# A change to a kernel

A Trainium2 kernel in raw Bass. Each change is traced through the code before it is run; then its result is given, and at the end why.

## The inputs

From the reference program:

~~~python
D_MODEL = 2048
BATCH = 1
SEQ = 512
DEPTH = 2
N_MEM = 256
Q_BLOCK = 128
RMS_EPS = 1e-6
NEG_INF = -1e30
MAX_POS_OFFSET = 1024
S5_WIDTH = 1024
S5_GROUP = 16
S5_GROUPS = S5_WIDTH // S5_GROUP
S5_STATE = 64
S5_DT_MIN = 1e-3
S5_DT_MAX = 1e-1
FOX_HEADS = 8
FOX_HEAD_DIM = 128
FOX_WIDTH = FOX_HEADS * FOX_HEAD_DIM
FOX_FORGET_BIAS = 2.0
MEM_HEADS = 4
MEM_HEAD_DIM = 128
MEM_WIDTH = MEM_HEADS * MEM_HEAD_DIM
MLA_HEADS = 8
MLA_Q_RANK = 512
MLA_KV_RANK = 512
MLA_NOPE = 128
MLA_ROPE = 64
MLA_V = 128
MLA_WIDTH = MLA_HEADS * MLA_V
ROPE_THETA = 10000.0
NSA_HEADS = 8
NSA_KV_GROUPS = 2
NSA_HEAD_DIM = 128
NSA_WIDTH = NSA_HEADS * NSA_HEAD_DIM
NSA_KV = NSA_KV_GROUPS * NSA_HEAD_DIM
NSA_CMP_LEN = 32
NSA_CMP_STRIDE = 16
NSA_CMP_HIDDEN = 256
NSA_SLC_BLOCK = 64
NSA_SLC_TOPK = 16
NSA_WINDOW = 512
FORCE_SCORE = 1e6
T5_BUCKETS = 32
T5_MAX_DIST = 1024
N_EVEN = (DEPTH + 1) // 2
N_ODD = DEPTH // 2
EVEN_IN = sum(EVEN_SPLITS)
ODD_IN = sum(ODD_SPLITS)
~~~

The reference program's inputs, by name, type and shape:

~~~text
x: float32 [1, 512, 2048]
mem: float32 [1, 256, 2048]
positions: int32 [1, 512]
norm_g: float32 [2, 2048]
mem_norm_g: float32 [2048]
final_norm_g: float32 [2048]
t5_table: float32 [32, 8]
w_out: float32 [2, 2560, 2048]
mem_w_kv: float32 [2, 2048, 1024]
even_w_in: float32 [1, 2048, 7176]
s5_lam_re: float32 [1, 64, 64]
s5_lam_im: float32 [1, 64, 64]
s5_log_dt: float32 [1, 64]
s5_b_re: float32 [1, 64, 64, 16]
s5_b_im: float32 [1, 64, 64, 16]
s5_c_re: float32 [1, 64, 16, 64]
s5_c_im: float32 [1, 64, 16, 64]
s5_d: float32 [1, 64, 16]
s5_w_glu: float32 [1, 1024, 1024]
fox_b_f: float32 [1, 8]
odd_w_in: float32 [1, 2048, 6744]
mla_g_cq: float32 [1, 512]
mla_g_ckv: float32 [1, 512]
mla_w_uq: float32 [1, 512, 1536]
mla_w_ukv: float32 [1, 512, 2048]
nsa_cmp_pe: float32 [1, 2, 32, 128]
nsa_cmp_w1: float32 [1, 2, 4096, 256]
nsa_cmp_w2: float32 [1, 2, 256, 128]
~~~

## The kernel

This version passes the check below. Parts that the changes do not touch are left out, as marked.

~~~python
import numpy as np
import math
from contextlib import ExitStack
import concourse.bass as bass
from concourse import mybir
F32 = mybir.dt.float32
F32R = mybir.dt.float32r
I32 = mybir.dt.int32
BF16 = mybir.dt.bfloat16
ACT = mybir.ActivationFunctionType
ALU = mybir.AluOpType
AX = mybir.AxisListType.X
ds = bass.ds
P = 128
D = 2048
T = 512
# ... lines 17 to 41 left out
def build(nc, a):
    x, mem = a["x"][0], a["mem"][0]
    out = a["out"][0]
    with ExitStack() as ctx:
        def sb(name, shape, dt=F32):
            return ctx.enter_context(nc.sbuf_tensor(name, shape, dt))
        def sem(name):
            return ctx.enter_context(nc.semaphore(name))
# ... lines 50 to 61 left out
        A = sb("A", [P, 40, T], F32R)
        stage = sb("stage", [P, 4, COLS])
        with nc.sbuf_tensor("S", [P, 16384], F32, side="right") as S:
            pass
        S_rounded = ctx.enter_context(nc.sbuf_tensor("S_rounded", [P, 16384], F32R, side="right"))
# ... lines 67 to 74 left out
        fast_sum, fast_act, fast_dve, fast_fin = sem("fast_sum"), sem("fast_act"), sem("fast_dve"), sem("fast_fin")
        w_hi = sem("w_hi")
        w_lo = sem("w_lo")
        slot_used = sem("slot_used")
        banks_free = sem("banks_free")
# ... lines 80 to 85 stand in the diff
        const_ok = sem("const_ok")
        gains_first = sem("gains_first")
        gnat = S[0:4 * KD, 16256:16384]
        rows_in = [sem(f"rows_in{t}") for t in range(4)]
        MEM_PIECES = [slice(0, 256), slice(256, 512), slice(512, 1024), slice(1024, 1536), slice(1536, 2048)]
# ... lines 91 to 110 left out
        def job(name, w, k_tiles, chunks, cols=COLS, nf=4, mode="F", n=T, hi=0, lo=16, to_stage=True, parts=None, turned=(), spc=None, pair=False):
            spc = spc or k_tiles // 2
            j = dict(name=name, w=w.rearrange("(k p) n -> p k n", p=P), spc=spc, chunks=chunks, cols=cols,
# ... lines 114 to 121 left out
            j["more_slots"] = PAIR_SLOTS - 2 * spc if pair else 0
            j["more_banks"] = PAIR_READS - 2 * nf if pair else 0
            j["more_done"] = PAIR_PRODUCTS - 2 * (nf - 1) if pair else 0
            count["slot"] += spc * chunks + j["more_slots"]
# ... lines 126 to 138 left out
        E2 = job("E2", w_even[:, 5120:5128], KD, 1, cols=8, nf=1, spc=1)
        last_free[:] = banks_of_e1
        GLU = job("GLU", a["s5_w_glu"][0], 8, 2, hi=32, lo=8, to_stage=False)
# ... lines 142 to 145 left out
        FAST = dict(slot0=count["slot"], stored0=count["stored"])
# ... lines 147 to 164 left out
        def sp_slot(sp, j, c, s, n, q, rounds, early, part0):
            if not early:
                sp.wait_ge(w_lo, n - 3)
            if j is O1L and s < RAW:
                sp.wait_ge(w_lo, O1L["slot0"])
# ... lines 170 to 187 left out
        def act_slot(act, j, n, q, rounds, early):
            halves = 0
            if isinstance(n, int):
                pairs = list(range(O1["slot0"] + O1["spc"], O1["slot0"] + 2 * O1["spc"])) + list(range(O2["slot0"], O2["slot0"] + O2["spc"]))
                halves = len([m for m in pairs if m <= n and m % RAW == n % RAW])
                halves -= len([m for m in range(FAST["slot0"], O1L["slot0"]) if m <= n and m % RAW == n % RAW])
            added = added_slots()
            if isinstance(n, int) and n in added:
                k = added.index(n)
                act.wait_ge(w_added[k % 2], 16 * (k // 2 + 1) + added_before(n))
            else:
                skipped = len([m for m in added if m < (n if isinstance(n, int) else j["slot0"]) and m % RAW == q])
                act.wait_ge(w_loaded[q], rounds * 16 + 16 * (1 + halves - skipped))
            if not early:
                act.wait_ge(slot_used, n - 3)
            if j is E2:
                nc.scalar.activation(gate_split(q, 0), gate_raw(q), ACT.Copy).then_inc(w_hi, 1)
                return
            nc.scalar.activation(wsp[:, q, 0, :, 0:j["cols"]], wraw[:, q, :, 0:j["cols"]], ACT.Copy).then_inc(w_hi, 1)
# ... lines 207 to 213 left out
        def pe_part(pe, j, c, s, n, q, free, bank, m0, m1, waits=True):
            turned = j["mode"] == "T" or (isinstance(c, int) and c in j["turned"])
            nf = j["nf"]
            for m in range(m0, m1):
                kk, f, i = m // (3 * nf), m // 3 % nf, m % 3
                if s == j["spc"] - 1 or (s == 0 and (j is OUT0A or j is OUT1A)):
# ... lines 220 to 234 left out
                if turned:
                    lhs = A[:, tile, o + f * P:o + f * P + P]
                    rhs = wsp[:, q, wp, kk, :]
                    dst = PS[:, bank + f, :]
                else:
                    lhs = wsp[:, q, wp, kk, f * P:f * P + min(P, j["cols"])]
                    rhs = A[:, tile, o:o + j["n"]]
                    dst = PS[0:min(P, j["cols"]), bank + f, 0:j["n"]]
                mm = nc.tensor.matmul(dst, lhs, rhs, start=(s == 0 and kk == 0 and i == 0),
                                      stop=(s == j["spc"] - 1 and kk == 1 and i == 2))
                if s == j["spc"] - 1 and kk == 1 and i == 2 and f < nf - 1:
                    mm.then_inc(bank_done, 1)
                if m == 6 * nf - 1:
                    mm.then_inc(slot_used, 1)
        def pe_slot(pe, j, c, s, n, q, free, bank=0):
            pe_part(pe, j, c, s, n, q, free, bank, 0, 6 * j["nf"])
        def chunk_slots(j, c):
            for s in range(j["spc"]):
                base = j["slot0"] + s
                if isinstance(c, int):
                    n = base + c * j["spc"] + (j["more_slots"] if c == 3 else 0)
                    yield s, n, n % RAW, n // RAW, n < RAW
                else:
                    assert j["spc"] % RAW == 0
                    yield s, c * j["spc"] + base, base % RAW, c * (j["spc"] // RAW) + base // RAW, False
# ... lines 260 to 262 left out
        def pe_free(j, c):
# ... lines 264 to 272 left out
            if j is GLU and c == 1:
                free[0] = E2["bank0"] + 1
            return free, second
        def pe_rows_last(pe, j, c, held, midway=None):
# ... lines 277 to 279 left out
            for f in range(4):
                for s, n, q, r, early in slots[-held:]:
                    if f == 0:
                        pe.wait_ge(w_lo, n + 1)
                    if f == 3 and s == j["spc"] - 1 and midway:
                        midway()
                    for m in range(6):
                        kk, i = m // 3, m % 3
                        wp, ap = ((0, j["hi"]), (0, j["lo"]), (1, j["hi"]))[i]
                        mm = nc.tensor.matmul(PS[:, 4 + f, :], A[:, ap + 2 * s + kk, f * P:f * P + P], wsp[:, q, wp, kk, :], start=False,
                                              stop=(s == j["spc"] - 1 and m == 5))
                    if f == 3:
                        mm.then_inc(slot_used, 1)
# ... lines 293 to 301 left out
        def pe_forget_gates(pe):
# ... lines 303 to 307 left out
            for kt in order:
                first, last = kt == order[0], kt == order[-1]
                for low in ((False, True) if first else (True, False)):
                    rows, ap = (8, E2["lo"]) if low else (16, E2["hi"])
# ... lines 312 to 315 left out
            mm.then_inc(slot_used, 1)
# ... lines 317 to 325 left out
        def dve_evac_rows(dve, j):
# ... lines 327 to 330 left out
            for f in range(4):
                dve.wait_ge(*((bank_done, j["done0"] + f + 1) if f < 3 else (slot_used, j["slot0"] + j["spc"])))
                dve.wait_ge(row_scales, 3)
                nc.vector.tensor_tensor(stage[:, f, 0:NMEM], PS[:, f, 0:NMEM], memB, ALU.mult).then_inc(banks_free, 1)
        def act_evac_cols(act, j):
            act.wait_ge(stored, 16 * j["stored0"])
            act.wait_ge(rows_ok, 1)
            for f in range(2):
                act.wait_ge(*((bank_done, j["done0"] + 1) if f < 1 else (slot_used, j["slot0"] + j["spc"])))
                nc.scalar.activation(stage[:, f, :], PS[:, f, :], ACT.Copy, scale=memR[:, f:f + 1]).then_inc(banks_free, 1)
            act_store(act, j, 0)
        def act_evac(act, j, c, func=ACT.Copy, scale=1.0):
            if not (isinstance(c, int) and c * 1 + j["stored0"] == 0):
                act.wait_ge(stored, c * 16 + j["stored0"] * 16)
            for f in range(j["nf"]):
                if f < j["nf"] - 1:
                    act.wait_ge(bank_done, c * (j["nf"] - 1) + (j["done0"] + f + 1))
                else:
                    act.wait_ge(slot_used, c * j["spc"] + (j["slot0"] + j["spc"]))
                n = j["n"] if j["mode"] == "F" else COLS
                rows, bank = (16, 4) if j is E2 else (min(P, j["cols"]), 6 if j is O2 else f)
                nc.scalar.activation(stage[0:rows, f, 0:n], PS[0:rows, bank, 0:n], func, scale=scale).then_inc(banks_free, 1)
# ... lines 353 to 361 left out
        def store_rows(j, c):
# ... lines 363 to 367 left out
            rows = lambda v: v.rearrange("(f p) t -> p f t", p=P)
# ... lines 369 to 449 left out
        def act_scale(act, v, t, cs):
            o, i, r = scaled_rows(v, t, cs)
            nc.scalar.activation(o, i, ACT.Copy, scale=r).then_inc(scale_act, 1)
# ... lines 453 to 468 left out
        def act_first(act, kk):
            j, (_, n, q, r, early) = plan[0], first_slots(plan[0])[0]
            act.wait_ge(w_loaded[q], 16)
            nc.scalar.activation(wsp[:, q, 0, kk, :], wraw[:, q, kk, :], ACT.Copy).then_inc(*((first_hi, 1) if kk == 0 else (w_hi, 1)))
# ... lines 473 to 550 left out
        def dve_tile(dve, v, k):
# ... lines 552 to 555 left out
            if k == 8 and v["k"] == 1:
                dve.wait_ge(slot_used, E0["slot0"])
# ... lines 558 to 560 left out
        def pe_tile(pe, v, k):
# ... lines 562 to 571 left out
            rows = scaled if v["k"] == 2 else hrows
# ... lines 573 to 626 left out
        def act_half_tile(act, v, h, k):
            bank, cs = half_bank(h, k)
            act.wait_ge(half_pe, 2 * h + k // 2 + 1)
            nc.scalar.activation(normed(v, k, False)[:, 256 * h:256 * h + 256], PS[:, bank, cs], ACT.Copy, scale=gcol[:, v["g"], k:k + 1]).then_inc(half_hi, 1)
# ... lines 631 to 636 left out
        def pe_half_slot(pe, j, s, h, kk):
# ... lines 638 to 648 left out
            if h == 1 and kk == 1:
                mm.then_inc(slot_used, 1)
# ... lines 651 to 877 left out
        def act_prep(act, s):
            if s == 5:
                act.wait_ge(prepT, 1)
                nc.scalar.activation(prm, PS[:, 4, 0:256].rearrange("p (k j) -> p k j", k=8), ACT.Copy).then_inc(prepE, 1)
            if s == 7:
                act.wait_ge(prepT, 2)
                for i in range(2):
                    for h in range(2):
                        for e in range(2):
                            src = PS[e * 64:e * 64 + 64, 4 + 2 * i + h, :].rearrange("p (j k c) -> p j k c", j=16, k=2)[:, :, e, :]
                            nc.scalar.activation(ct[e * 64:e * 64 + 64, i, 16 * h:16 * h + 16, :], src, ACT.Copy).then_inc(prepE, 1)
# ... lines 889 to 1106 left out
        def act_kt(act, m):
# ... lines 1108 to 1110 left out
            nc.scalar.activation(KT, PS[:, 7, 0:128], ACT.Copy).then_inc(kt_ev, 1)
# ... lines 1112 to 1114 left out
        def act_u(act, m):
            act.wait_ge(u_in, 32 * (m + 1))
            act.wait_ge(*((set_pe, 3 * m - 1) if m else (cprime, 7)))
            nc.scalar.activation(Ug.rearrange("p g (s c) -> p s g c", s=8), Un.rearrange("p s (g c) -> p s g c", g=4), ACT.Copy).then_inc(set_ev, 1)
        def act_set(act, m):
# ... lines 1120 to 1122 left out
            for i in range(2):
                nc.scalar.activation(WT[:, i], PS[:, 4 + i, :].rearrange("p (j q) -> p j q", j=4), ACT.Copy).then_inc(set_ev, 1)
# ... lines 1125 to 1127 left out
            nc.scalar.activation(US.rearrange("p (e k) n -> p k e n", e=2), PS[:, 6, :].rearrange("p (k e n) -> p k e n", k=4, e=2), ACT.Copy).then_inc(set_ev, 1)
# ... lines 1129 to 1137 left out
        def act_x(act, m):
# ... lines 1139 to 1141 left out
            nc.scalar.activation(BU, PS[:, 4, :].rearrange("p (i j n) -> p i j n", i=2, j=4), ACT.Copy).then_inc(x_ev, 1)
# ... lines 1143 to 1154 left out
        def act_y(act, m):
# ... lines 1156 to 1158 left out
            nc.scalar.activation(Yn.rearrange("p t (j c) -> p j t c", j=4), PS[:, 7, :].rearrange("p (j t c) -> p j t c", j=4, t=8),
                                 ACT.Copy).then_inc(yn_ev, 1)
# ... lines 1161 to 1167 left out
        def act_yt(act, m):
# ... lines 1169 to 1171 left out
            for late in range(2):
                src = PS[64 - 64 * late:128 - 64 * late, 4, :].rearrange("p (u e n) -> p u e n", u=4, e=2)
                nc.scalar.activation(yT.rearrange("p e n (u b) -> p b u e n", b=2)[:, late], src, ACT.Copy).then_inc(y_ev, 1)
# ... lines 1175 to 1229 left out
        def act_z(act, s):
# ... lines 1231 to 1238 left out
            if s in (6, 7):
# ... lines 1240 to 1242 left out
                nc.scalar.activation(A[:, 32 + k:36 + k, :], zS[:, k:k + 4, :], ACT.Copy).then_inc(zhi_ok, 1)
        def dve_z(dve, i):
            dve.wait_ge(gates_half, 1)
            for k in (2 * i, 2 * i + 1):
                dve.wait_ge(zhi_ok, 1 + k // 4)
                nc.vector.tensor_tensor(A[:, 8 + k, :], zS[:, k, :], A[:, 32 + k, :].bitcast(F32), ALU.subtract).then_inc(zlo_ok, 1)
# ... lines 1249 to 1252 left out
        def act_glu(act, c):
            for f in range(4):
                k = 4 * c + f
                act.wait_ge(*((bank_done, GLU["done0"] + 3 * c + f + 1) if f < 3 else (slot_used, GLU["slot0"] + 4 * (c + 1))))
# ... lines 1257 to 1259 left out
        def dve_glu(dve, c):
            for f in range(4):
                k = 4 * c + f
                dve.wait_ge(banks_free, GLU["bank0"] + k + 1)
# ... lines 1264 to 1269 left out
                nc.vector.tensor_copy(A[:, k, :], yvS[k % 2]).then_inc(mixs, 1)
                dve.wait_ge(mixs, 3 * k + 2)
                nc.vector.tensor_tensor(A[:, KM + k, :], yvS[k % 2], A[:, k, :].bitcast(F32), ALU.subtract).then_inc(mixs, 1)
# ... lines 1273 to 1309 left out
        X_BLOCK = {"P6": (1, 0), "P1": (0, 0), "P7": (0, 1)}
# ... lines 1311 to 1358 left out
        def act_x_high(act, j, i, p):
            if (i, p) in X_AFTER:
                act.wait_ge(slot_used, j["slot0"] + j["spc"] + X_AFTER[i, p])
            act.wait_ge(comb, comb_at(j, "s%d" % (5 - i), p))
            nc.scalar.activation(x_sum(i, False, p), x_temp(i, p), ACT.Copy).then_inc(comb_hi, 1)
# ... lines 1364 to 1391 left out
        def x_tile(j, product, kt, low):
            if product in X_BLOCK:
                rows, half = X_BLOCK[product]
# ... lines 1395 to 1397 left out
        def pe_pair(pe, j):
            for i, product, s, n, q, r in pair_slots(j):
# ... lines 1400 to 1414 left out
                mm.then_inc(slot_used, 1)
# ... lines 1416 to 1455 left out
        def act_half_high(act, product):
            i = HALF_OF[product]
            for p in range(2):
# ... lines 1459 to 1463 left out
                nc.scalar.activation(half_sum(product, False, p), half_temp(i, p), ACT.Copy).then_inc(comb_hi, 1)
# ... lines 1465 to 1506 left out
        def sp_fast(sp, e):
            for s in range(2):
                if e:
                    sp.wait_ge(w_lo, fast_slot(e - 1, "P2", s) + 1)
                else:
                    sp.wait_ge(w_lo, max(n for n in range(FAST["slot0"] - RAW, FAST["slot0"]) if n % RAW == 2 + s) + 1)
                sp_fast_load(sp, e, 0, 0, 1, s)
            for s in range(2):
                if e:
                    sp.wait_ge(w_lo, fast_slot(e - 1, "P7", s) + 1)
                else:
                    sp.wait_ge(w_lo, max(n for n in range(FAST["slot0"] - RAW, FAST["slot0"]) if n % RAW == s) + 1)
# ... lines 1519 to 1571 left out
        def fast_done(eng, e, product):
            eng.wait_ge(slot_used, fast_slot(e, product, 1) + 1)
        def act_fast_first(act, e):
# ... lines 1575 to 1577 left out
            nc.scalar.activation(fast_acc, fast_product(e, "P5"), ACT.Copy).then_inc(fast_act, 1)
        def act_fast_cross(act, e):
            fast_done(act, e, "P1")
            act.wait_ge(stored, 16 * (FAST["stored0"] + e))
            nc.scalar.activation(fast_out(0, 1), fast_product(e, "P1"), ACT.Copy).then_inc(fast_act, 1)
        def act_fast_finish(act, e):
            cc_ = FAST_CHUNKS[e][0]
            act.wait_ge(fast_dve, FAST_READS * (e + 1))
            if cc_ in (2, 3, 7):
                nc.scalar.activation(stage[:, :, :], stage[:, :, :], ACT.Copy, scale=INV_SQ).then_inc(fast_fin, 1)
# ... lines 1588 to 1639 left out
        def act_fast(act, e):
            for i in range(14):
# ... lines 1642 to 1660 left out
                act.wait_ge(slot_used, n - 3)
                nc.scalar.activation(fast_split(n % RAW, 0), fast_raw(FAST_RAW[product], s), ACT.Copy).then_inc(w_hi, 1)
# ... lines 1663 to 1679 left out
        def fast_moving(product, kt, low):
            if product in X_BLOCK:
                rows, half = X_BLOCK[product]
                return A[:, (16 if low else 0) + 8 * half + kt, 256 * rows:256 * rows + 256]
            return half_sum(product, low, kt // 4)[:, kt % 4, :]
        def fast_moving_both(product, kt):
            if product in X_BLOCK:
                rows, half = X_BLOCK[product]
# ... lines 1688 to 1725 left out
        def pe_fast(pe, e):
            for i in range(14):
# ... lines 1728 to 1734 left out
                mm.then_inc(slot_used, 1)
                if (e, i) in ((2, 0), (3, 3)):
                    pe_c_half(pe, e - 2)
        def dve_pair_read(dve, j, product, f):
# ... lines 1739 to 1741 left out
            dve.wait_ge(*((bank_done, j["done0"] + 3 + done + 1) if f == 0 else (slot_used, j["slot0"] + j["spc"] + end + 1)))
# ... lines 1743 to 1747 left out
        def dve_sums_and_pair(dve, j, h0):
            slots = list(chunk_slots(j, 0))
            dve.wait_ge(a_fin, (2 if j is OUT0B else MLA.done) + HEADS0)
            dve.wait_ge(slot_used, j["slot0"])
# ... lines 1752 to 1818 left out
        a_ld, a_vld, a_gl = [[sem(f"att_{n}{r}") for r in range(2)] for n in ("qk_in", "v_in", "gate_in")]
# ... lines 1820 to 1846 left out
        def num(b, k, c):
            return b * k + c
# ... lines 1849 to 1858 left out
        def pe_scores(pe, t, b, x):
# ... lines 1860 to 1862 left out
            if x % t.uph == 0:
                pe.wait_ge(t.ld[r], b * t.ld_inc + (t.ld_inc * (1 - t.b0) + t.ld0))
            wait(pe, t.ex, b, t.upp, x - 3)
            u["score"](pe, bank, r, b, x)
        def dve_max(dve, t, b, x):
# ... lines 1868 to 1870 left out
            dve.wait_ge(t.sc, num(b, t.upp, x + 1))
# ... lines 1872 to 1878 left out
        def act_exp(act, t, b, x):
            u = unit(t, x)
            w, c = u["w"], x % 4
            act.wait_ge(t.mx, num(b, t.upp, x + 1))
# ... lines 1883 to 1886 left out
        def dve_recip(dve, t, b, x):
            c = x % 4
            dve.wait_ge(t.ex, num(b, t.upp, x + 1))
            wait(dve, t.nr, b, t.upp, x - 3)
            nc.vector.reciprocal(stats[:, 12 + c:13 + c], stats[:, 8 + c:9 + c]).then_inc(t.rc, 1)
        def dve_norm_p(dve, t, b, x):
            u = unit(t, x)
            w, c = u["w"], x % 4
            dve.wait_ge(t.rc, num(b, t.upp, x + 1))
# ... lines 1896 to 1900 left out
        def pe_turn(pe, t, b, x):
            u = unit(t, x)
            pe.wait_ge(t.nr, num(b, t.upp, x + 1))
# ... lines 1904 to 1907 left out
        def act_turned(act, t, b, x):
            u = unit(t, x)
            n = u["nb"] * P
            act.wait_ge(t.tr, num(b, t.upp, x + 1))
            wait(act, t.pv, b, t.upp, x - 1)
            nc.scalar.activation(t.pt[x % 2][:, 0:n], PS[:, TB[x % 2], 0:n], ACT.Copy).then_inc(t.ev, 1)
        def pe_values(pe, t, b, x):
# ... lines 1915 to 1917 left out
            if x % t.uph == 0:
                if t.vt:
                    pe.wait_ge(t.vte, num(b, 2, h0 + 1 + t.v0))
                wait(pe, t.fin0, b, 2, h0 - 1)
            pe.wait_ge(t.ev, num(b, t.upp, x + 1))
# ... lines 1923 to 1930 left out
        def pe_vt(pe, t, b, x):
# ... lines 1932 to 1937 left out
            else:
                pe.wait_ge(t.vte, num(b, 2, h + k + t.v0))
# ... lines 1940 to 1942 left out
        def act_vt(act, t, b, x):
# ... lines 1944 to 1947 left out
            act.wait_ge(t.vtp, num(b, 2, h + k + 1 + t.v0))
            nc.scalar.activation(t.v[r][:, k, :, :], PS[:, OB[r], :].rearrange("p (j d) -> p j d", j=4), ACT.Copy).then_inc(t.vte, 1)
        def dve_finish(dve, t, b, h, part):
            r = h % 2
            tile = num(b, 2, t.tile0 + h)
            if part == 0:
                dve.wait_ge(t.pv, num(b, t.upp, t.uph * (h + 1)))
# ... lines 1955 to 1957 left out
            if part == 1:
                dve.wait_ge(t.fin0, num(b, 2, h + 1))
                nc.vector.tensor_copy(A[:, ds(tile, 1), :], t.tmp[r].unsqueeze(1)).then_inc(t.fin1, 1)
            if part == 2:
                dve.wait_ge(t.fin1, num(b, 2, h + 1))
# ... lines 1963 to 2022 left out
        def act_att(act, t):
            def body(b, xs, tail=False):
                first = isinstance(b, int) and b == t.b0
# ... lines 2026 to 2042 left out
        def pool_mla(pool, t):
            def gate(r, head, row):
                wait(pool, t.fin0, *head)
                pool.dma_start(t.inp[r][-1], yO[ds(num(*row) * P + 4096, P), :]).then_inc(t.gl[r], 16)
            gate(0, (t.b0, 2, -1), (t.b0, 2, -2 * t.b0))
# ... lines 2048 to 2052 left out
            for b in range(t.b0 + 1, t.b0 + t.pairs):
                h = 2 * (b - t.b0)
# ... lines 2055 to 2062 left out
                gate(1, (b, 2, -2), (b, 2, -1 - 2 * t.b0))
# ... lines 2064 to 2070 left out
                gate(0, (b, 2, -1), (b, 2, -2 * t.b0))
            gate(1, (t.b0 + t.pairs, 2, -2), (t.b0 + t.pairs, 2, -1 - 2 * t.b0))
        def causal_mask(bank, w):
            return nc.tensor.matmul(bank[:, w - P:w], identR[:, :], masknegR[:, :], start=False, stop=True)
        ORDER = (3, 0, 2, 1)
        def blocks(score, v, bias=None, gate=None, full=None):
            return [dict(i=i, w=full or (i + 1) * P, nb=(full or (i + 1) * P) // P, score=score(i), v=v, bias=bias, gate=gate,
                         first=True, last=True) for i in ORDER]
# ... lines 2079 to 2086 left out
        def pe_ukv_last(pe, m0, m1):
            first = UKV["bank0"] + 12
            for m in range(m0, m1):
                f, s, kk, i = m // 12, m // 6 % 2, m // 3 % 2, m % 3
                n = UKV["slot0"] + 3 * UKV["spc"] + s
# ... lines 2092 to 2096 left out
                mm = nc.tensor.matmul(PS[:, UKV_BANK[f], :], wsp[:, n % RAW, wp, kk, f * P:f * P + P], A[:, ap + 2 * s + kk, :],
# ... lines 2098 to 2100 left out
                if f == 3 and m % 6 == 5:
                    mm.then_inc(slot_used, 1)
        def act_ukv_last(act, f):
            if f == 0:
                act.wait_ge(stored, 16 * (UKV["stored0"] + 3))
            act.wait_ge(*((bank_done, UKV["done0"] + 9 + f + 1) if f < 3 else (slot_used, UKV["slot0"] + 4 * UKV["spc"])))
            nc.scalar.activation(stage[:, f, :], PS[:, UKV_BANK[f], :], ACT.Copy).then_inc(banks_free, 1)
# ... lines 2108 to 2151 left out
        def seq_fill(pe, t, m0, m1):
            j = t.fill
            while m0 < m1:
                slot = m0 // 24
                c, s = slot // j["spc"], slot % j["spc"]
                n = j["slot0"] + slot
# ... lines 2158 to 2160 left out
                if c == 0 and t.l == 1 and m0 % 24 == 0:
                    pe.wait_ge(MLA.fin, MLA.done - 6 + 2 * s)
                pe_part(pe, j, c, s, n, n % RAW, pe_free(j, c)[0], 0, m0 - 24 * slot, m2 - 24 * slot)
                m0 = m2
        def seq_split(eng, slot_fn, t, slots):
            j = t.fill
            for slot in slots:
                n = j["slot0"] + slot
# ... lines 2169 to 2183 left out
        def seq_scores(pe, t, x):
# ... lines 2185 to 2187 left out
            if u["k"] == 0:
                pe.wait_ge(a_ld[u["r"]], t.ld0[0] + u["ld"])
            if x >= 2:
                pe.wait_ge(a_ex, U - 1)
            elif x == 0:
                pe.wait_ge(*((a_ex, U) if t.l else (banks_free, GLU["bank0"] + 8)))
# ... lines 2194 to 2201 left out
        def seq_values(pe, t, x):
            u, U = t.units[x], t.u0 + x
            if u["k"] == 0:
                pe.wait_ge(a_vld[u["r"]], t.vld0 + u["vld"])
                pe.wait_ge(a_fin0, t.h0 + u["H"])
            pe.wait_ge(a_ev, U + 1)
            i = u["i"]
            for j_ in range(u["nb"]):
# ... lines 2210 to 2215 stand in the diff
                seq_resid(act, t, x)
                seq_split(act, lambda e, n, q, r: act_slot(e, t.fill, n, q, r, False), t, t.splits.get(x, ()))
                if 0 <= x - LT < len(t.units):
# ... lines 2219 to 2224 stand in the diff
            j = t.fill
            for c, e in enumerate(t.chunk_end):
                if x == e + 3 + 2 * t.l:
                    act_store(act, j, c)
                if x == e + 6 + 5 * t.l and c < 3:
# ... lines 2230 to 2233 left out
        def seq_turned(act, t, x):
# ... lines 2235 to 2239 left out
            nc.scalar.activation(seqT[x % 2][:, 0:n], PS[:, 6, 0:n], ACT.Copy).then_inc(a_ev, 1)
# ... lines 2241 to 2248 left out
        def dve_seq(dve, t):
            j = t.fill
            late = t.adds.get(t.steps, t.adds.get(t.steps + 1)) == (3, 3)
            for x in range(t.steps + 3):
                if late and x == t.steps:
                    seq_add(dve, t, 3, 3)
                if x - LV in t.end:
                    seq_finish(dve, t, t.end.index(x - LV))
                if x in t.adds and not (late and t.adds[x] == (3, 3)):
                    seq_add(dve, t, *t.adds[x])
                seq_split(dve, lambda e, n, q, r: dve_slot(e, j, n, q), t, t.splits.get(x - 1, ()))
                if x < len(t.units):
# ... lines 2261 to 2266 stand in the diff
                dve.wait_ge(resid_in, 16 * (4 * t.l + c + 1))
            if f < 3:
                dve.wait_ge(bank_done, 3 * c + j["done0"] + f + 1)
            else:
                dve.wait_ge(slot_used, j["slot0"] + 4 * (c + 1))
# ... lines 2272 to 2296 left out
        def seq_finish(dve, t, H):
# ... lines 2298 to 2304 left out
            nc.vector.tensor_copy(A[:, 8 + H, :], seqO[r]).then_inc(a_fin1, 1)
            dve.wait_ge(a_fin1, G + 1)
            nc.vector.tensor_tensor(A[:, KM + 8 + H, :], seqO[r], A[:, 8 + H, :].bitcast(F32), ALU.subtract).then_inc(a_fin, 1)
        def pool_seq(pool, t, early=0):
            def qk(H):
# ... lines 2310 to 2313 left out
                t.units[t.start[H]]["load_qk"](pool, a_ld[H % 2])
# ... lines 2315 to 2322 left out
            if early == 1:
                qk(0)
                return
            n = len(t.start)
            for H in range(n):
                if H == 0 and early == 0:
                    qk(0)
                if H == 0 and n > 1:
                    v(0)
                    qk(1)
# ... lines 2333 to 2335 left out
                if H + 1 < n:
                    qk(H + 1)
# ... lines 2338 to 2341 left out
        seqT = [s_tile(4096 + 512 * r) for r in range(2)]
        seqO = [s_tile(5120 + 512 * r) for r in range(2)]
        def head_units(H, units, **head):
            ld, vld = head.pop("ld"), head.pop("vld")
            out_ = []
# ... lines 2347 to 2363 stand in the diff
                pool.dma_start(seqV[r][:, 0, :, :], vE[:, h * P:(h + 1) * P].rearrange("(j p) d -> p j d", p=P)).then_inc(s_, 16)
            return head_units(h, [dict(i=i, w=(i + 1) * P, nb=i + 1, score=score(i), ready=1, at=0, v=lambda j_: seqV[r][:, 0, j_, :], bias=cumB[r][:, 0:(i + 1) * P],
                                       gate=None, first=True, last=True) for i in ORDER], ld=32 * (h // 2 + 1), vld=16 * (h // 2 + 1), vn=1,
                              out_gate=g, gate_rows=yE[5120 + h * P:5248 + h * P, :], load_qk=load_qk, load_v=load_v)
        def mem_head(l, h, y, q_row, g_row, ld0, vld0):
# ... lines 2369 to 2381 left out
            return head_units(H, [dict(i=i, w=NMEM, nb=2, score=score(i), ready=1, at=0, v=lambda j_: v[:, j_, :], bias=None, gate=None, first=True, last=True)
                                  for i in ORDER], ld=ld0 + 32 * (h // 2 + 1), vld=vld0 + 16 * (h // 2 + 1), vn=1,
# ... lines 2384 to 2428 left out
        def pool_t5_rows(pool):
            pool.wait_ge(slot_used, O1L["slot0"])
# ... lines 2431 to 2437 left out
        def dve_t5_start(dve, i):
# ... lines 2439 to 2444 left out
            for e in range(4):
                h = slice(32 * e, 32 * e + 32)
                nc.vector.tensor_copy(dB[i][h, 8 * e:8 * e + 8], dS[i][h, :]).then_inc(t5_step, 1)
            if i < 2:
                dve.wait_ge(t5_step, 6 + 8 * i)
                for e in range(4):
                    h = slice(32 * e, 32 * e + 32)
                    nc.vector.tensor_tensor(dS[i + 1][h, :], dS[i][h, :], dB[i][h, 8 * e:8 * e + 8], ALU.subtract).then_inc(t5_step, 1)
        def dve_t5_at(dve):
            dve.wait_ge(const_in, 6 * 16)
            dve.wait_ge(slot_used, O1L["slot0"])
            for e in range(4):
                h = slice(32 * e, 32 * e + 32)
# ... lines 2458 to 2470 left out
        def pe_t5(pe, n0):
            for n in range(n0, n0 + 2):
# ... lines 2473 to 2483 left out
                for j_ in range(4):
                    rows = slice(32 * j_, 32 * j_ + 32)
                    mm = nc.tensor.matmul(bank[rows, w - P:w], identB[:, rows], mixB[:, 112 - 16 * g:240 - 16 * g], start=False, stop=True)
                mm.then_inc(t5_pe, 1)
        def act_t5_row(act, n):
# ... lines 2489 to 2495 left out
            nc.scalar.activation(rowS[n % 2][:, 0:w], bank[:, 0:w], ACT.Copy).then_inc(t5_row, 1)
            nc.scalar.activation(rowS[n % 2][:, w:w + w // 16 - 1], bank[:, 31:w:16], ACT.Copy).then_inc(t5_row, 1)
# ... lines 2498 to 2507 left out
        w1A = [A[:, 20 + 4 * r:24 + 4 * r, :].rearrange("p k t -> p (k t)").rearrange("p (l h) -> p l h", l=8) for r in range(2)]
# ... lines 2509 to 2540 left out
        def pool_w1(pool, n):
            if n >= 2:
                pool.wait_ge(w1_used, n - 1)
            else:
                pool.wait_ge(slot_used, O2["slot0"] + 4 + 2 * n)
# ... lines 2546 to 2593 left out
        def dve_cn_high(dve, half):
            dve.wait_ge(slot_used, O1L["slot0"])
            for k in range(4 * half, 4 * half + 4):
                dve.wait_ge(cn_step, cn_at(k, False))
                nc.vector.tensor_copy(A[:, 32 + k, :], cS[k]).then_inc(cn_step, 1)
        def dve_cn_low(dve, i):
            dve.wait_ge(slot_used, O2["slot0"] + 1 + i)
            for k in (2 * i, 2 * i + 1):
                dve.wait_ge(cn_step, cn_at(k, True))
                nc.vector.tensor_tensor(A[:, k, :], cS[k], A[:, 32 + k, :].bitcast(F32), ALU.subtract).then_inc(cn_ok, 1)
# ... lines 2604 to 2609 left out
        def act_c(act, i):
            if i == 0:
                act.wait_ge(c_in, 32)
                act.wait_ge(slot_used, fast_slot(len(FAST_CHUNKS) - 1, "P2", 1) + 1)
# ... lines 2614 to 2647 left out
        def act_tail(act):
# ... lines 2649 to 2651 left out
            for g in range(29):
                if g - 1 in T5_HOOK:
                    act_t5_pair(act, T5_HOOK.index(g - 1))
# ... lines 2655 to 2669 left out
                if g in (17, 19, 21):
                    act_evac(act, UQ, (g - 17) // 2, ACT.Copy, MLA.scale)
# ... lines 2672 to 2684 left out
        def dve_tail(dve):
# ... lines 2686 to 2691 left out
            for g in range(28):
# ... lines 2693 to 2705 left out
                if g == 3:
                    dve_t5_pair(dve, T5_HOOK.index(2) + 2)
# ... lines 2708 to 2722 left out
                if g != 3 and g - 1 in T5_HOOK[:-2]:
                    dve_t5_pair(dve, T5_HOOK.index(g - 1) + 2)
            dve_c2(dve)
        def pe_tail(pe, g):
            if g in T5_HOOK:
                pe_t5(pe, 2 * T5_HOOK.index(g))
            if g in W1_HOOK:
                pe_w1(pe, W1_HOOK.index(g))
# ... lines 2731 to 2765 left out
        def act_w1_out(act, k):
            act.wait_ge(w1_used, 4 * k + 4)
            nc.scalar.activation(hidS[:, k, :], PS[:, 6 + k, 0:256], ACT.Copy).then_inc(w1_out, 1)
# ... lines 2769 to 2778 left out
            mm.then_inc(cmp2_pe, 1)
        def mla_score(i):
            def score(pe, bank, r, b, x):
                w = (i + 1) * P
# ... lines 2783 to 2789 stand in the diff
            return score
        MLA = Att("mla", 8, blocks(mla_score, lambda r, j_: MLA.v[r][:, 0, j_, :]), 0, 8, 0, 4, 5120, (2,), 192.0 ** -0.5)
# ... lines 2792 to 2803 stand in the diff
            act.wait_ge(rope_ok, h + 3)
            if h >= 2:
                act.wait_ge(MLA.sc, MLA.upp * MLA.b0 + MLA.uph * (h - 1))
# ... lines 2807 to 2813 stand in the diff
            return h if 1 < h < t.heads else None
        MLA.inp[0] = [s_tile(10752), s_tile(12288), s_tile(13312), s_tile(9216)]
        qa, qb = s_tile(11776), s_tile(12800)
        angS, turnS = s_tile(13824), s_tile(14336)
# ... lines 2818 to 2852 left out
            nc.scalar.activation(cosR, cosR, ACT.Sin, scale=-1.0, bias=half_pi).then_inc(rope_tab, 1)
        def pool_turn(pool, n):
            nc.gpsimd.tensor_tensor(qa, qa, cosR, ALU.mult).then_inc(rope_c, 1)
            nc.gpsimd.tensor_tensor(qb, qb, sinR, ALU.mult).then_inc(rope_c, 1)
            pool.wait_ge(rope_c, n * 2 + 2)
# ... lines 2858 to 2864 stand in the diff
            pool_rotary(pool, lambda e, o, n: quD[ds(h * 192 + (192 * e + P + o), n), :], rope_ld)
        def pool_rotary_turn(pool, h):
            pool.wait_ge(rope_ld, h * 48 + 96)
            pool_turn(pool, h // 2 + 1)
        def mla_qkv(pool, h, r, s_):
# ... lines 2870 to 2873 left out
            pool.dma_start(MLA.inp[r][0], quD[ds(h * 192, P), :]).then_inc(s_, 16)
# ... lines 2875 to 2878 left out
        a_tiles = lambda k, n: A[:, k:k + n, :].rearrange("p k t -> p (k t)").bitcast(F32)
        nsaK0 = A[:, 16:20, :].rearrange("p k t -> p (k t)").bitcast(F32)
# ... lines 2881 to 2886 left out
        def nsa_head(h):
# ... lines 2888 to 2911 left out
            for i in ORDER:
# ... lines 2913 to 2943 left out
        QUARTERS = [slice(COLS * c, COLS * c + COLS) for c in range(4)]
# ... lines 2945 to 2952 left out
        def dve_last_row(dve, t):
            col = slice(t, t + 1)
            dve.wait_ge(*((bank_done, OUT1B["done0"] + OUT1B["more_done"] + 9 + t + 1) if t < 3 else (slot_used, OUT1B["slot0"] + OUT1B["more_slots"] + 4 * OUT1B["spc"])))
# ... lines 2956 to 2971 left out
        def act_last_row(act, t):
# ... lines 2973 to 2976 left out
            for c in range(2):
                v = hrows[:, t, QUARTERS[c]]
                nc.scalar.activation(v, v, ACT.Copy, scale=inv[:, t:t + 1]).then_inc(fin_act, 1)
# ... lines 2980 to 2990 left out
        def _(sp):
# ... lines 2992 to 2995 left out
            for j in plan[1:]:
# ... lines 2997 to 2999 left out
                for c0, c1, _ in j["parts"]:
                    if j["spc"] % RAW == 0 and c1 - c0 > 2:
# ... lines 3002 to 3013 left out
        def _(pool):
# ... lines 3015 to 3095 left out
            mla_qkv(pool, 0, 0, MLA.ld[0])
# ... lines 3097 to 3099 left out
            mla_qkv(pool, 1, 1, MLA.ld[1])
            pool_cmp_out(pool)
            pool_mla(pool, MLA)
            pool.wait_ge(slot_used, OUT1A["slot0"])
# ... lines 3104 to 3106 left out
            pool.wait_ge(MLA.fin, MLA.done)
            pool_seq(pool, SEQ1, 2)
            pool.wait_ge(a_fin, MLA.done + HEADS0)
# ... lines 3110 to 3115 left out
        def _(act):
# ... lines 3117 to 3140 left out
            for m in range(10):
                act_chunk(act, E1, m + (S5C - 2), lambda: act_evac(act, E1, m + (S5C - 3), ACT.Silu if m in (8, 9) else ACT.Copy, INV_SQ if m in (2, 3) else 1.0), act_s5(act, m))
            act_chunk(act, E1, 11, lambda: act_evac(act, E1, 10, ACT.Copy, INV_SQ), lambda s: act_z(act, s))
            act_split(act, E2, 0)
            act_split(act, GLU, 0)
            act_evac(act, E1, 11, ACT.Silu)
            act_split(act, GLU, 1)
            act_split(act, GLU, 2)
            act_evac(act, E2, 0)
            act_split(act, GLU, 3)
            act_chunk(act, GLU, 1, lambda: None)
            act_forget(act)
# ... lines 3153 to 3158 stand in the diff
            act_sqrt_ahead(act)
            act_split(act, O1, 0)
            act_split(act, O1, 1)
            act_row_square(act, NORMS[2], 0)
            act_row_square(act, NORMS[2], 1)
            act_row_root(act, NORMS[2], 0)
            act_scale(act, NORMS[2], 1, slice(0, 512))
# ... lines 3166 to 3170 left out
            act_scale(act, NORMS[2], 3, slice(0, 512))
# ... lines 3172 to 3189 left out
            act_att(act, MLA)
# ... lines 3191 to 3197 left out
        def _(pe):
# ... lines 3199 to 3201 left out
            for j in plan[1:4]:
                pe_chunk(pe, j, 0, lambda s: pe_early(pe, plan.index(j), s))
# ... lines 3204 to 3213 left out
            pe_chunk(pe, GLU, 0, lambda s: pe.wait_ge(zlo_ok, 2 * s + 4) if s < 3 else None)
            pe_chunk(pe, GLU, 1)
            pe.wait_ge(banks_free, GLU["bank0"] + 4)
# ... lines 3217 to 3247 left out
            pe_att(pe, MLA)
            pe.wait_ge(MLA.fin0, 2 * MLA.b0 + 7)
            pe_seq(pe, SEQ1)
            pe_chunk_of_heads(pe, OUT1B, MLA.done)
# ... lines 3252 to 3254 left out
        def _(dve):
# ... lines 3256 to 3287 left out
            dve_split(dve, GLU, 0)
            dve_split(dve, GLU, 1)
            dve_z(dve, 0)
            dve_z(dve, 1)
            dve_split(dve, GLU, 2)
            dve_z(dve, 2)
            dve_split(dve, GLU, 3)
            dve_z(dve, 3)
            dve_chunk(dve, GLU, 1)
            dve_forget(dve)
            split0 = lambda e, n, q, r: dve_slot(e, OUT0A, n, q)
            dve_glu(dve, 0)
# ... lines 3300 to 3305 stand in the diff
            dve_split(dve, O1, 0)
            dve_split(dve, O1, 1)
            dve_out_row(dve, OUT0B, 3, 16, 0)
            dve_out_row(dve, OUT0B, 3, 16, 1)
            dve_row_root(dve, NORMS[2], 0)
            dve_scale(dve, NORMS[2], 0, slice(0, 512))
# ... lines 3312 to 3318 left out
            dve_scale(dve, NORMS[2], 2, slice(0, 512))
# ... lines 3320 to 3335 left out
            dve_att(dve, MLA)
# ... lines 3337 to 3363 left out
~~~

## The check

Each version is built for the chip and then run in the instruction-level simulator with its race detector on. The run must end, and the outputs must be finite and agree with the reference within bounds. A version can fail by a data race, a semaphore race, a deadlock, NaN or inf, wrong values, a read of memory that it has not written, or a refusal by the build. The simulator fills memory that was never written with NaN and refuses most reads of bytes that still belong to an earlier tile.

## Change 1, to the kernel above

~~~diff
--- before.py
+++ after.py
@@ -80,6 +80,8 @@
         bank_done = sem("bank_done")
         stored = sem("stored")
         ident_ok = sem("ident_ok")
+        rot_high, rot_low = sem("operand_high"), sem("operand_low")
+        FOX_SPLITS = 16
         mask_ok = sem("mask_ok")
         gains_in = sem("gains_in")
         gains_pe, gains_ok = sem("gains_pe"), sem("gains_ok")
@@ -2210,6 +2212,7 @@
                 mm = nc.tensor.matmul(PS[:, 7, i * P:i * P + P], u["v"](j_), seqT[x % 2][:, j_ * P:j_ * P + P],
                                       start=(j_ == 0 and u["first"]), stop=(j_ == u["nb"] - 1 and u["last"]))
             mm.then_inc(a_pv, 1)
+        FOX_AHEAD = 2
         def act_seq(act, t):
             seq_resid_load(act, t, 0)
             for x in range(t.steps):
@@ -2219,6 +2222,8 @@
                     seq_turned(act, t, x - LT)
                 if x < len(t.units):
                     seq_exp(act, t, x)
+                if not t.l and x + FOX_AHEAD in t.start[1:8]:
+                    act_fox_high(act, t.start.index(x + FOX_AHEAD))
             for x in range(t.steps, t.steps + 6):
                 seq_resid(act, t, x)
         def seq_resid(act, t, x):
@@ -2261,6 +2266,8 @@
                     seq_max(dve, t, x)
                 if 0 <= x - 1 < len(t.units):
                     seq_norm(dve, t, x - 1)
+                if not t.l and x + FOX_AHEAD in t.start[1:8]:
+                    dve_fox_low(dve, t.start.index(x + FOX_AHEAD))
         def seq_add(dve, t, c, f):
             j = t.fill
             if f == 0:
@@ -2347,17 +2354,37 @@
             for k, u in enumerate(units):
                 out_.append(dict(u, H=H, r=H % 2, k=k, ld=ld, vld=vld, vn=head["vn"], **{n: head[n] for n in ("out_gate", "gate_rows", "load_qk", "load_v")}))
             return out_
+        foxH = [[A[:, 14 + r, :], A[:, 34 + r, :]] for r in range(2)]
+        def fox_operands(h):
+            o = 8192 + 1536 * (h % 2)
+            return [(S_rounded[:, o + 512 * i:o + 512 * i + 512], foxH[h % 2][i]) for i in range(2)]
+        def act_fox_high(act, h):
+            act.wait_ge(a_ld[h % 2], 32 * (h // 2 + 1))
+            if h == 0:
+                act.wait_ge(slot_used, GLU["slot0"] + 2 * GLU["spc"])
+            for whole, high_ in fox_operands(h):
+                nc.scalar.activation(high_, whole.bitcast(F32), ACT.Copy).then_inc(rot_high, 1)
+        def dve_fox_low(dve, h):
+            dve.wait_ge(rot_high, 2 * h + 2)
+            for whole, high_ in fox_operands(h):
+                nc.vector.tensor_tensor(whole, whole.bitcast(F32), high_.bitcast(F32), ALU.subtract).then_inc(rot_low, 1)
         def fox_head(h):
             r = h % 2
             q, k, g = [S[:, 8192 + 1536 * r + 512 * i:8704 + 1536 * r + 512 * i] for i in range(3)]
             def score(i):
                 def run(pe, bank):
                     w = (i + 1) * P
-                    nc.tensor.matmul(bank[:, 0:w], q[:, i * P:i * P + P], k[:, 0:w], start=True, stop=False)
+                    (q_low, q_high), (k_low, k_high) = fox_operands(h)
+                    rows = slice(i * P, i * P + P)
+                    if i == ORDER[0]:
+                        pe.wait_ge(rot_low, 2 * h + 2)
+                    nc.tensor.matmul(bank[:, 0:w], q_high[:, rows], k_high[:, 0:w], start=True, stop=False)
+                    nc.tensor.matmul(bank[:, 0:w], q_low[:, rows], k_high[:, 0:w], start=False, stop=False)
+                    nc.tensor.matmul(bank[:, 0:w], q_high[:, rows], k_low[:, 0:w], start=False, stop=False)
                     return causal_mask(bank, w)
                 return run
             def load_qk(pool, s_):
-                qk = S[:, 8192 + 1536 * r:9216 + 1536 * r].rearrange("p (s t) -> p s t", s=2)
+                qk = S_rounded[:, 8192 + 1536 * r:9216 + 1536 * r].bitcast(F32).rearrange("p (s t) -> p s t", s=2)
                 pool.dma_start(qk, yE[2048:4096, :].rearrange("(s r) t -> r s t", s=2)[h * P:(h + 1) * P, :, :]).then_inc(s_, 16)
                 pool.dma_start(cumB[r], cumD[h:h + 1, :].broadcast_to([P, T])).then_inc(s_, 16)
             def load_v(pool, s_):
@@ -2783,7 +2810,7 @@
                 q, k = MLA.inp[r][0], MLA.inp[r][1]
                 nc.tensor.matmul(bank[:, 0:w], q[:, i * P:i * P + P], k[:, 0:w], start=True, stop=False)
                 if x % 4 == 0:
-                    pe.wait_ge(rot_low, num(b, 2, x // 4 + 2 - 2 * MLA.b0))
+                    pe.wait_ge(rot_low, FOX_SPLITS + num(b, 2, x // 4 + 2 - 2 * MLA.b0))
                 for part in range(2):
                     nc.tensor.matmul(bank[:, 0:w], rotQ[r][:, i * P:i * P + P], rotK[part][:, 0:w], start=False, stop=False)
                 causal_mask(bank, w).then_inc(MLA.sc, 1)
@@ -2792,12 +2819,11 @@
         MLA.ld_inc = 32
         qrS, krS = s_tile(10240), s_tile(11264)
         rotQ, rotK = [A[:, 8 + e, :] for e in range(2)], [A[:, 10 + part, :] for part in range(2)]
-        rot_high, rot_low = sem("rot_high"), sem("rot_low")
         def act_rot_keys(act):
             act.wait_ge(rope_ok, 2)
             nc.scalar.activation(rotK[0], krS, ACT.Copy).then_inc(rot_high, 1)
         def dve_rot_keys(dve):
-            dve.wait_ge(rot_high, 1)
+            dve.wait_ge(rot_high, FOX_SPLITS + 1)
             nc.vector.tensor_tensor(rotK[1], krS, rotK[0].bitcast(F32), ALU.subtract).then_inc(rot_low, 1)
         def act_rot(act, h):
             half = slice(64 * (h % 2), 64 * (h % 2) + 64)
@@ -2807,7 +2833,7 @@
             nc.scalar.activation(rotQ[h % 2][half, :], qrS[half, :], ACT.Copy).then_inc(rot_high, 1)
         def dve_rot(dve, h):
             half, other = [slice(64 * e, 64 * e + 64) for e in (h % 2, 1 - h % 2)]
-            dve.wait_ge(rot_high, h + 2)
+            dve.wait_ge(rot_high, FOX_SPLITS + h + 2)
             nc.vector.tensor_tensor(rotQ[h % 2][other, :], qrS[half, :], rotQ[h % 2][half, :].bitcast(F32), ALU.subtract).then_inc(rot_low, 1)
         def rot_at(t, b, x):
             h = 2 * (b - t.b0) + {1: 1, 6: 2}.get(x, -100)
@@ -2858,7 +2884,7 @@
         def pool_sum(pool, dst, e, h=0):
             half = slice(64 * e, 64 * e + 64)
             if h >= 2:
-                pool.wait_ge(rot_low, h)
+                pool.wait_ge(rot_low, FOX_SPLITS + h)
             nc.gpsimd.tensor_tensor(dst[half, :], qa[half, :], qb[half, :], ALU.add).then_inc(rope_ok, 1)
         def pool_rotary_load(pool, h):
             pool.wait_ge(rope_ok, h + 2)
@@ -3153,6 +3179,7 @@
             act_glu(act, 0)
             seq_split(act, lambda e, n, q, r: act_slot(e, OUT0A, n, q, r, False), SEQ0, range(2))
             act_glu(act, 1)
+            act_fox_high(act, 0)
             act_seq(act, SEQ0)
             act_sums_and_pair(act, OUT0B, NORMS[2])
             act_chunk(act, OUT0B, 3, lambda: None, lambda s: act_square_part(act, NORMS[2], s - 2) if s in (3, 4) else None)
@@ -3300,6 +3327,7 @@
             seq_split(dve, split0, SEQ0, (0, 1))
             dve_glu(dve, 1)
             dve_att_start(dve)
+            dve_fox_low(dve, 0)
             dve_seq(dve, SEQ0)
             dve_sums_and_pair(dve, OUT0B, 16)
             dve_chunk(dve, OUT0B, 3, lambda s: dve_after_pair(dve, OUT0B, s))
~~~

### Trace

1. Hunks in order.
 - `rot_high`, `rot_low` are created early under new names; `FOX_SPLITS = 16` is added.
 - `FOX_AHEAD = 2`; `act_seq` calls `act_fox_high` at the end of step x when x + 2 is in `t.start[1:8]`.
 - `dve_seq` calls `dve_fox_low` at the same steps.
 - `foxH` takes A tiles 14, 34 (r = 0) and 15, 35 (r = 1). The q and k bytes of S, 8192 + 1536·r, become low parts in place. Fox scores become three F32R products, and `load_qk` writes the same bytes through `S_rounded`.
 - `mla_score`, `dve_rot_keys`, `dve_rot` and `pool_sum` add 16 to their waits; the old semaphore line goes.
 - ACT and DVE get a call for head 0 before their sequence.

2. Semaphore totals. Per head ACT increments `rot_high` twice and DVE increments `rot_low` twice. Heads: 0 by the direct call, 1 to 7 by `t.start[1:8]`; 8 × 2 = 16 = `FOX_SPLITS`. Head 0 waits for 2, head 4 for 10, head 7 for 16. Afterwards the rotary keys bring 17 and head h of MLA brings 16 + h + 2, as `dve_rot` waits. `pool_sum` for h = 2 waits for 18, which is keys plus heads 0 and 1 less one, the same relation as the old value 2. `mla_score` has the same shift. Each semaphore has one incrementing engine, so a threshold names one increment. Two semaphores replace two. Every printed wait is shifted; the call sites of `act_rot_keys` are left out, but they serve the MLA stage, which follows `act_seq(act, SEQ0)`.

3. Can `FOX_SPLITS + num(...)` be a register expression with the integer on the left? `rot_at` tests `1 < h < t.heads` and `act_rot` slices by `64 * (h % 2)`, so b and h are Python numbers in MLA on ACT and DVE, where these run. The sums in `dve_rot` and `pool_sum` are plain integers; in `mla_score`, on PE, b is a register value inside the `Fori` over pairs, so there the sum is a register expression with the integer on the left.

4. Are A tiles 14, 15, 34, 35 free? GLU has `hi=32, lo=8` over 8 tiles: 32..39 and 8..15. All four tiles are GLU operands. `act_fox_high(0)` waits for `slot_used >= GLU["slot0"] + 2 * GLU["spc"]`; spc = 8 // 2 = 4 and there are 2 chunks, so this is the last GLU slot. The increment is on a matmul, and the Trainium skill's TensorE page states that matmuls complete in program order. Head 1 uses 15 and 35 later on the same ACT queue. The DVE's reads of tiles 32 + k in `dve_z` precede `zlo_ok`, which gates the GLU matmuls. This point is ordered.

5. Who else writes these tiles in SEQ0? `dve_glu` writes k and KM + k for k below 8; `seq_finish` writes 8 + H and KM + 8 + H. With a mixer width of 1024 + 1024 + 512 = 2560, KM comes out as 20, matching the 40 tiles of A. Head 6 then finishes into 14 and 34, head 7 into 15 and 35; heads 0 to 5 use 8..13 and 28..33, memory heads 16..19 and 36..39. Does finish of head 6 destroy an operand still needed? Set r = 0 is used by heads 0, 2, 4, 6, and finish 6 follows the values of head 6, hence its scores. Set r = 1 is untouched until finish 7, after head 7's scores. The fill OUT0A, having the GLU outputs as its K tiles, would read 0..7 and 20..27; its job line is left out.

6. Reuse of `foxH[r]` by head h while PE reads head h − 2. With four units per head, start[h] = 4h and the call comes at x = 4h − 2, after `seq_exp(x)`. For h = 2, x = 6: the exponential of unit 6 needs its maximum, which needs its score, and PE issued units 0..3 earlier. For h = 7, x = 26; head 5 ended at unit 23. The write after read is ordered through PE, DVE and ACT.

7. Data for one head. ACT waits for `a_ld[h % 2] >= 32 * (h // 2 + 1)`: two DMAs of 16 each, so full completion, as the DMA page requires. It reads both whole tiles and writes both highs. DVE waits for 2h + 2, so both reads are over before `whole` is overwritten. The subtraction reads and writes the same addresses element by element, fp32 with two tensor inputs, so no two-port mode splits the access. PE waits for `rot_low >= 2 * h + 2` at `i == ORDER[0]`, i = 3, the first unit of each head; units 0, 2, 1 follow on the same queue. PE keeps its own `a_ld` wait in `seq_scores`.

8. Is the next load ordered after the in-place write? `load_qk` for h + 2 needed to follow head h's scores already; those now follow the DVE write through `rot_low`. The `qk` wait itself is in left-out lines. The old code read q and k on PE only, and any wait that covers PE's last score covers ACT's and DVE's earlier accesses transitively.

9. Deadlock between engines? PE score 4h already needs exp(4h − 2), by `pe.wait_ge(a_ex, U - 1)`. ACT's new call stands directly after that exp, so it needs nothing more of PE. DVE has issued max(4h − 2) and norm(4h − 3) before blocking on `rot_high`, so ACT reaches its call. The new demand is that load h arrives before DVE proceeds to step 4h − 1. It could hang only if load h depended on an ACT or DVE action at that step or later. The load reuses q, k and `cumB` of head h − 2, last scored at unit 4h − 5, whose maximum is already past. Pool's previous entry is v of head h − 1, going by `v(0)` before `qk(1)`, and that needs head h − 3. The remaining Pool waits are left out. Nothing printed forms a cycle.

10. Head 0: ACT blocks after `act_glu(act, 1)`, DVE after `dve_glu(dve, 1)` and `dve_att_start`. Load 0 needs stored projections and gates, produced by `act_forget` and `dve_forget`, both earlier on their queues. Work after the block (residual load, splits, exp 0) is not a source for q, k or `cumD`.

11. Legality and values. `fox_operands` yields (q low, q high), then (k low, k high), unpacked in that order. Both matmul operands are F32R; highs lie in A (F32R) and lows are written through `S_rounded` as F32R, so each has a rounded writer. The DMA goes F32 to F32 through the bitcast, hence no cast on Pool. The three products drop only low × low. One bank, w at most 512, `start=True` on the first alone, and `causal_mask` closes with stop and is still returned for the increment.

12. Weighing. No fault follows from the printed lines. The riskiest access is ACT's write of A tiles 14 and 34 while GLU operands live there, closed by `act.wait_ge(slot_used, GLU["slot0"] + 2 * GLU["spc"])`. The next riskiest is the Pool load needed two steps sooner, which depends on left-out waits but has a lead of a whole head. The forecast is a pass.

Verdict before the run: it passes the check (chance of passing: 82 in 100).

### Result

The version passed the check. It also gave the right result on a Trainium2 chip.

## Why change 1 passed

A near version read memory that it had not written, or went out of bounds:

~~~text
RuntimeError: Attempt to read data for sbuf tensor S_rounded (id: 11) accessed memory that's potentially conflicting with
  - S (line 64, 
~~~

From that version to this one:

~~~diff
--- before.py
+++ after.py
@@ -2385,5 +2385,5 @@
                 return run
             def load_qk(pool, s_):
-                qk = S[:, 8192 + 1536 * r:9216 + 1536 * r].rearrange("p (s t) -> p s t", s=2)
+                qk = S_rounded[:, 8192 + 1536 * r:9216 + 1536 * r].bitcast(F32).rearrange("p (s t) -> p s t", s=2)
                 pool.dma_start(qk, yE[2048:4096, :].rearrange("(s r) t -> r s t", s=2)[h * P:(h + 1) * P, :, :]).then_inc(s_, 16)
                 pool.dma_start(cumB[r], cumD[h:h + 1, :].broadcast_to([P, T])).then_inc(s_, 16)
~~~

The place most easily broken is the name under which head h's q and k bytes are filled. `S` is allocated and released, then `S_rounded` is allocated with the same size and side over the same bytes. `fox_operands` now reads them as `whole`, a slice of `S_rounded`, first in `act_fox_high` and again in `dve_fox_low`. The fill in `load_qk` must therefore use that tensor too: `qk = S_rounded[:, 8192 + 1536 * r:9216 + 1536 * r].bitcast(F32)`.

The near version filled them through `S[:, 8192 + 1536 * r:...]`. Its run stopped on a read of `S_rounded` "potentially conflicting with" `S`, likely the first `whole.bitcast(F32)` read on ACT. The rule comes from the message and the check's text: most reads under one tensor of bytes written under the other are refused. The bitcast keeps the DMA F32 to F32. The Trainium skill's DMA page says that a float32r destination always casts and that casts are for GpSimd only; the issuing queue here is Pool, so a cast would be allowed there, but no run shown here tests the fill without the bitcast.

For timing, `a_ld`, then `rot_high` at 2h + 2, then `rot_low` at 2h + 2 order load, high, low and score. Sixteen increments precede the rotary ones, matched by `FOX_SPLITS`.

The trace in hindsight. The forecast was right, but the deciding point was only touched: step 1 notes that `load_qk` writes "through `S_rounded`", and step 11 justifies the new line only by "hence no cast on Pool". Neither says that the read of `whole` requires the fill under that name.

Step 12 is false in "has a lead of a whole head". Head h − 2 occupies units 4h − 8 to 4h − 5, so its set is free only after unit 4h − 5 is scored, and the split stands at step 4h − 2: three steps.

Step 5 (`KM`, OUT0A's tiles), step 8 (the wait before reload), step 9 (the Pool waits) and step 10 (sources of load 0) rested on left-out lines. The pass settles their doubts for the checker, and the chip run gave the right result.

To carry over. When a change makes engines read bytes through a second tensor laid over the first, check that the DMA or instruction filling those bytes writes through that same tensor, besides checking the semaphores.
